# A change to a kernel

A Trainium2 kernel in Tile. Each change is traced through the code before it is run; then its result is given, and at the end why.

## The inputs

From the reference program:

~~~python
D_MODEL = 2048
BATCH = 1
SEQ = 256
DEPTH = 1
DEC_BATCH = 8
DEC_SEQ = 1
PAST_LEN = 2048
PAGE_SIZE = 128
D_MIX = D_MODEL
D_A = D_MIX // 2
D_B = D_MIX - D_A
H_A = 4
DK = D_A // H_A
DV = D_A // H_A
G_B = 8
CONV_W = 3
D_FF = 5504
CHUNK = 64
GATE_CAP = 15.0
EPS = 1e-6
D_IN_TOT = 4 * D_A + 2 * H_A + 3 * D_B
kernel_name = "hymba_mlstm_shortconv_macaron_step"
_drawn_inputs = setup_inputs
def setup_inputs(seed: int = 0) -> dict:
    key = jax.random.key(seed)
    ks = iter(jax.random.split(key, 32))
    f32 = jnp.float32
    def nrm(shape, scale):
        return jax.random.normal(next(ks), shape, f32) * scale
    def gain(shape):
        return 1.0 + nrm(shape, 0.05)
    b_in = jax.random.normal(next(ks), (DEPTH, H_A), f32) * 0.1
    b_fg = 3.0 + jax.random.normal(next(ks), (DEPTH, H_A), f32) * 0.1
    return {
        "x_prompt": nrm((BATCH, SEQ, D_MODEL), 1.0),
        "x_sample": nrm((DEC_BATCH, DEC_SEQ, D_MODEL), 1.0),
        "state_mlstm_C": nrm((DEPTH, DEC_BATCH, H_A, DK, DV), 0.1),
        "state_mlstm_n": nrm((DEPTH, DEC_BATCH, H_A, DK), 0.1),
        "state_mlstm_m": nrm((DEPTH, DEC_BATCH, H_A), 1.0),
        "state_conv": nrm((DEPTH, DEC_BATCH, CONV_W - 1, D_B), 1.0),
        "norm_ffn1": gain((DEPTH, D_MODEL)),
        "ffn1_gate": nrm((DEPTH, D_MODEL, D_FF), D_MODEL ** -0.5),
        "ffn1_up": nrm((DEPTH, D_MODEL, D_FF), D_MODEL ** -0.5),
        "ffn1_down": nrm((DEPTH, D_FF, D_MODEL), D_FF ** -0.5),
        "norm_mix": gain((DEPTH, D_MODEL)),
        "w_in": nrm((DEPTH, D_MODEL, D_IN_TOT), D_MODEL ** -0.5),
        "b_gates": jnp.concatenate([b_in, b_fg], axis=-1),
        "conv_w": nrm((DEPTH, CONV_W, D_B), CONV_W ** -0.5),
        "conv_b": nrm((DEPTH, D_B), 0.02),
        "norm_mlstm": gain((DEPTH, D_A)),
        "norm_conv": gain((DEPTH, D_B)),
        "w_out": nrm((DEPTH, D_MIX, D_MODEL), D_MIX ** -0.5),
        "norm_ffn2": gain((DEPTH, D_MODEL)),
        "ffn2_gate": nrm((DEPTH, D_MODEL, D_FF), D_MODEL ** -0.5),
        "ffn2_up": nrm((DEPTH, D_MODEL, D_FF), D_MODEL ** -0.5),
        "ffn2_down": nrm((DEPTH, D_FF, D_MODEL), D_FF ** -0.5),
        "norm_final": gain((D_MODEL,)),
    }
def setup_inputs(seed=0):
    import zlib
    import numpy as np
    out = dict(_drawn_inputs(seed))
    spreads = {}
    factors = {'conv_b': 4.82, 'norm_mlstm': 3.775, 'norm_ffn2': 3.65}
    for name, (base, spread) in spreads.items():
        noise = np.random.default_rng([zlib.crc32(name.encode()), seed]).standard_normal(out[name].shape)
        drawn = base * np.exp(spread * noise) if base else spread * noise
        out[name] = __import__('jax').numpy.asarray(drawn.astype(out[name].dtype))
    for name, factor in factors.items():
        out[name] = (out[name] * factor).astype(out[name].dtype)
    return out
~~~

## The kernel

This version passes the check below. Parts that the changes do not touch are left out, as marked.

~~~python
from contextlib import ExitStack
import concourse.bass as bass
import concourse.tile as tile
from concourse import mybir
from concourse.masks import make_identity
from concourse._compat import with_exitstack
F32 = mybir.dt.float32
F32R = mybir.dt.float32r
F16 = mybir.dt.float16
AF = mybir.ActivationFunctionType
ALU = mybir.AluOpType
D = 2048
KB = D // 128
SEQ = 256
NS = 8
T = SEQ + NS
DFF = 5504
NFB = DFF // 128
# ... lines 19 to 24 left out
WK = 8
WARM = 29
SW, SX, S3 = 2.0**14, 2.0**8, 2.0**8
SA = {"1": 2.0**9, "2": 2.0**7}
SEEN = 16
# ... lines 30 to 32 left out
SPANS = [slice(128, T), slice(0, 128)]
# ... lines 34 to 36 left out
SEVEN = list(range(7, 22, 3)) + list(range(22, NFB, 3))
TH = T // 2
# ... lines 39 to 47 left out
MIX_ORDER = "h0 c0 h1 c1 c2 h2 c3 c4 h3 c5 c6 c7 o0 o1 o2 o3 o4 o5 o6 o7".split()
# ... lines 49 to 51 left out
def weight_plan(a, apart=()):
    plan = []
    def add(key, src, n, m=128):
        parts = -(-n // WK)
        cut = [n * i // parts for i in range(parts + 1)]
        for k0, k1 in zip(cut, cut[1:]):
            plan.append((key, src[:, k0:k1, :], k1 - k0, m, 1))
    def ffn(layer, first):
        gu, d = a[f"w{layer}gu"], a[f"w{layer}d"]
        for half, blocks in enumerate(HALVES):
            for j in blocks:
                if j >= first and j not in apart:
                    add((layer, "g", j), gu[j, 0], KB)
                    add((layer, "u", j), gu[j, 1], KB)
            for db in range(KB):
                b0, b1 = blocks[0], blocks[-1] + 1
                add((layer, "d", half, db), d[db][:, b0:b1, :], b1 - b0)
    four = a["w1gu"][0:2].rearrange("j g p k m -> p (j g) k m")
    for k0, nk, j0, nj in FIRST:
        plan.append(("four", four[:, j0 : j0 + nj, k0 : k0 + nk, :], nj * nk, 128, nj))
    ffn("1", 2)
    add("gates", a["wg"], KB, 64)
    for item in MIX_ORDER:
        for b in mix_blocks(item):
            add(("in", b), a["win"][b], KB)
    half = KB // 2
    for k0 in (0, half):
        for db in range(2):
            add(("out", db), a["wout"][db][:, k0 : k0 + half], half)
    for db in range(2, KB):
        add(("out", db), a["wout"][db], KB)
    ffn("2", 0)
    return plan
def hymba_step(tc: tile.TileContext, a: dict):
    nc = tc.nc
    with tc.tile_pool(name="shared", bufs=1) as pool:
# ... lines 88 to 96 left out
        with tc.If(again == 0, preferred_fallthrough_block=False, label="held") as held:
            pass
        with held.Else():
            step(tc, a, shared)
@with_exitstack
def step(ctx: ExitStack, tc: tile.TileContext, a: dict, shared, bad=None):
# ... lines 103 to 105 left out
    half_size = bad is not None
    PART = F16 if half_size else F32R
    sw, sx, s3 = (SW, SX, S3) if half_size else (1.0, 1.0, 1.0)
    sa = SA if half_size else {"1": 1.0, "2": 1.0}
    AHEAD = 5 if half_size else 2
    queue = nc.gpsimd if half_size else nc.sync
    side = nc.gpsimd if half_size else nc.vector
    const = ctx.enter_context(tc.tile_pool(name="const", bufs=1))
    hpool = ctx.enter_context(tc.tile_pool(name="hpool", bufs=1))
    xpool = ctx.enter_context(tc.tile_pool(name="xpool", bufs=1))
    wpool = ctx.enter_context(tc.tile_pool(name="wpool", bufs=3))
    tmp = ctx.enter_context(tc.tile_pool(name="tmp", bufs=2))
    psum = ctx.enter_context(tc.tile_pool(name="psum", bufs=4, space=PSUM))
# ... lines 119 to 121 left out
    for kb in range(0, KB, 2):
        t = hpool.tile([128, 2, T], F32, name=f"h{kb}", tag=f"h{kb}")
        hpair.append(t)
        h += [t[:, 0, :], t[:, 1, :]]
    bg = const.tile([64, 1], F32, name="bg")
    queue.dma_start(bg, a["bg"])
# ... lines 128 to 130 left out
    if half_size:
# ... lines 132 to 138 left out
    if half_size:
        for _ in range(WARM):
            idle = psum.tile([128, 512], F32, tag="ps", name="idle", bufs=8)
# ... lines 142 to 145 left out
    for n, g in ((D, 1.0 / (sw * sx)), (D, 1.0), (HD, 1.0), (128, 1.0)):
# ... lines 147 to 150 left out
    if half_size:
        gains = const.tile([128, V_FIN], F32, name="gains")
    if half_size:
# ... lines 154 to 159 left out
    plan = weight_plan(a, SEVEN if half_size else ())
    ready = []
    def high(dst, src, scale=1.0):
        if half_size or not isinstance(scale, float):
            nc.scalar.activation(dst, src, AF.Copy, scale=scale)
        else:
            nc.scalar.copy(dst, src)
    def low(dst, src, hi, scale=1.0):
        hi = hi if half_size else hi.bitcast(F32)
        if half_size or not isinstance(scale, float):
            nc.vector.scalar_tensor_tensor(
                dst, src, scale, hi, op0=ALU.mult, op1=ALU.subtract
            )
        else:
            nc.vector.tensor_tensor(dst, src, hi, op=ALU.subtract)
    def fetch():
        if not plan:
            return
        key, src, n, m, several = plan.pop(0)
        raw = wpool.tile([128, WK, 128], F32, tag="wraw", name="wraw", bufs=AHEAD + 1)[:, :n, :m]
        dst = raw.rearrange("p (f k) m -> p f k m", f=several) if several > 1 else raw
        nc.sync.dma_start(dst, src)
        hi = wpool.tile([128, WK, 128], PART, tag="whi", name="whi", bufs=AHEAD + 1)
        lo = wpool.tile([128, WK, 128], PART, tag="wlo", name="wlo", bufs=AHEAD + 1)
# ... lines 184 to 195 stand in the diff
    def tick(step=None):
        if step is None:
            seq[0] = int(seq[0]) + 1
        else:
            seq[0] += step
        for fn, args in agenda.pop(seq[0], []):
            fn(*args)
    def bank():
        return psum.tile([128, 512], F32, tag="ps", name="ps", bufs=8)
    def three(ps, wh, wl, xk, first, last):
        nc.tensor.matmul(ps, wh, xk[:, 0, :], start=first, stop=False)
        nc.tensor.matmul(ps, wh, xk[:, 1, :], start=False, stop=False)
        nc.tensor.matmul(ps, wl, xk[:, 0, :], start=False, stop=last)
    def product(key, x, order, m=128):
        tick()
# ... lines 211 to 217 stand in the diff
            for i in range(n):
                three(
# ... lines 220 to 288 stand in the diff
            return lambda k: forms[k][:, :, n]
        work = (
            (p, 1, lambda k: x[k][:, :, left]), (p, 0, lambda k: x[k + 8][:, :, left]),
            (r, 0, form(3)),
        )
        if c == 1:
            work = (
                (q, 0, lambda k: x[k][:, :, right]), (q, 2, form(1)), (q, 1, form(0)),
                (p, 2, form(2)),
            )
        for f, (ps, col, b) in enumerate(work):
            out = ps[:, col * TH : (col + 1) * TH]
            for k in range(8):
                for term, (w, part) in enumerate(((hi, 0), (hi, 1), (lo, 0))):
                    nc.tensor.matmul(
                        out, w[:, f, k, :], b(k)[:, part, :], start=(k + term == 0),
                        stop=(k == 7 and term == 2),
                    )
            if f == 1:
                tick(0.5)
    def product_beside(key, x):
# ... lines 310 to 316 stand in the diff
            for k in range(0, n, 4):
                for term, (w, part) in enumerate(((hi, 0), (hi, 1), (lo, 0))):
                    for c in range(4):
                        nc.tensor.matmul(
                            ps[32 * c : 32 * c + 32], w[:, k + c, :32],
                            x[k0 + k + c][:, part, :], start=(k0 + k + term == 0),
                            stop=(k0 + k + 4 == KB and term == 2), tile_position=(0, 32 * c),
                        )
            if k0 + n < KB:
                fetch()
        return ps
    def products2(keys, x, order):
        ps = [bank()[:, :T] for _ in keys]
        k = 0
# ... lines 331 to 337 stand in the diff
                for i in range(n):
                    three(
                        ps[j], hi[:, i, :], lo[:, i, :], x[order[k + i]], k + i == 0,
                        k + i == len(order) - 1,
                    )
                fetch()
                if j == 0:
                    tick(0.5)
            k += n
        return ps
    def products_by_span(keys, x, order, spans):
        if len(spans) == 1:
            for key in keys:
                yield key, spans[0], product(key, x, order)
            return
        held = {key: [] for key in keys}
        for _ in range(len(ready) + len(plan)):
            if not ready:
                fetch()
            tile_ = ready.pop(0)
            held[tile_[0]].append(tile_)
            fetch()
        for cols in spans:
            for key in keys:
# ... lines 362 to 364 left out
                for n_, (_, hi, lo, n) in enumerate(held[key]):
                    for i in range(n):
                        three(
                            ps, hi[:, i, :], lo[:, i, :], x[order[k]][:, :, cols], k == 0,
                            k == len(order) - 1,
# ... lines 370 to 373 left out
                yield key, cols, ps
    def products4(x, ahead):
        ps = [bank()[:, :T] for _ in range(4)]
        ahead(FIRST[0])
        fetch()
        for g, (k0, nk, j0, nj) in enumerate(FIRST):
# ... lines 380 to 382 left out
            else:
                while len(ready) < AHEAD + 1:
                    fetch()
            _, hi, lo, _ = ready.pop(0)
            for n, (w, part) in enumerate(((hi, 0), (hi, 1), (lo, 0))):
# ... lines 388 to 394 left out
    def t264(tag, bufs=2, p=128):
        return tmp.tile([p, T], F32, tag=tag, name=tag, bufs=bufs)
    def split(dst, src, scale):
        high(dst[:, 0, :], src, scale)
        low(dst[:, 1, :], src, dst[:, 0, :], scale)
    stat = squares = None
    stats, norms, verdicts = [], [], []
    if half_size:
# ... lines 403 to 405 left out
        twins = const.tile([128, 2, 2 * len(SEVEN)], F32, name="twins")
        twin = iter(range(2 * len(SEVEN)))
    def watch(ps, rows=None):
        if half_size:
            j, n = len(stats), ps.shape[-1]
            stats.append(j)
            for r in rows or [slice(0, 128)]:
                nc.vector.tensor_reduce(
                    stat[r, j : j + 1], ps[r, n - SEEN : n], axis=mybir.AxisListType.X,
                    op=ALU.add, apply_absolute_value=True,
                )
    def watch_norm(ssum):
        if half_size:
            j = 2 * len(norms)
            norms.append(j)
            for i, op in enumerate((ALU.min, ALU.add)):
                nc.vector.tensor_reduce(
                    squares[:, j + i : j + i + 1], ssum, axis=mybir.AxisListType.X, op=op
                )
    def judge_pairs(pairs):
        one, other = pairs[:, 0], pairs[:, 1]
        n = one.shape[-1]
        ok = tmp.tile([128, 3, n], F32, tag="okp", name="okp", bufs=1)
# ... lines 429 to 440 left out
        nc.vector.tensor_reduce(all_ok, ok, axis=mybir.AxisListType.XY, op=ALU.min)
        verdicts.append(all_ok)
    def judge(x, bounds):
        n = x.shape[-1]
        ok = tmp.tile([128, NSTAT], F32, tag="ok", name="ok", bufs=1)[:, :n]
# ... lines 446 to 450 left out
        nc.vector.tensor_reduce(all_ok, ok, axis=mybir.AxisListType.X, op=ALU.min)
        verdicts.append(all_ok)
    def rsqrt(out, ssum, n, g=1.0, later=False):
        s = rs[n, g]
        w = ssum.shape[-1]
        narrow = w <= NS
        def part(tag):
            if narrow:
                return tmp.tile([128, NS], F32, tag=tag + "8", name=tag + "8", bufs=2)
            return t264(tag, 1)
        y = part("rs_y")
        nc.scalar.activation(
            y[:, :w], ssum, AF.Abs_reciprocal_sqrt, bias=eps[n, g], scale=1.0 / (n * s * s)
        )
        def newton():
# ... lines 466 to 469 left out
            nc.vector.scalar_tensor_tensor(
                q[:, :w], ssum, n * EPS, q[:, :w], op0=ALU.add, op1=ALU.mult
            )
            nc.vector.scalar_tensor_tensor(
                out, q[:, :w], 3.0 * n * s * s, y[:, :w], op0=ALU.add, op1=ALU.mult
# ... lines 475 to 478 left out
    def column_sums(*src):
        ps = bank()[:, : src[0].shape[-1]]
        for i, s in enumerate(src):
            nc.tensor.matmul(ps, ones, s, start=(i == 0), stop=(i == len(src) - 1))
        return ps
    class Norm:
        def __init__(self, tag, col):
            self.tag, self.col, self.x, self.acc = tag, col, [None] * KB, None
            self.forms = []
        def block(self, kb):
            self.cut(kb)
            self.square(kb)
        def cut(self, kb):
            x = xpool.tile([128, 2, T], PART, tag=f"x{kb}", name=f"x{self.tag}{kb}")
            gain = gains[:, self.col + kb : self.col + kb + 1]
            if half_size and self.col == V_N1 and kb == 0:
                nc.vector.tensor_scalar(
                    x[:, 0, :], h[0], vecs[:, self.col : self.col + 1], sx, op0=ALU.mult,
                    op1=ALU.mult,
                )
                nc.vector.tensor_scalar_mul(gains, vecs[:, :V_FIN], sx)
                low(x[:, 1, :], h[0], x[:, 0, :], gain)
            else:
                split(x, h[kb], gain)
# ... lines 503 to 522 stand in the diff
            side.tensor_tensor(sq, h[kb], h[kb], op=ALU.mult)
            if new:
                self.acc = sq
            else:
                side.tensor_tensor(self.acc, self.acc, sq, op=ALU.add)
        def square_pairs(self, pool, pairs):
            for i in pairs:
                sq = pool.tile([128, 2, T], F32, tag=f"f{i}", name=f"sq{i}")
                nc.scalar.activation(sq, hpair[i], AF.Square)
                if i == 0:
                    self.acc = sq
                else:
                    nc.vector.tensor_tensor(self.acc, self.acc, sq, op=ALU.add)
                if i == KB // 2 - 1:
                    acc = t264("acc", 1)
                    nc.vector.tensor_tensor(acc, self.acc[:, 0], self.acc[:, 1], op=ALU.add)
                    self.acc = acc
        def finish_span(self, cols, *rest):
            self.ssum = column_sums(self.acc[:, cols], *rest)
            newton = rsqrt(self.r[:, cols], self.ssum, D, later=True)
            if half_size:
                j = len(stats)
                stats.append(j)
                nc.scalar.activation(
                    t264("ta")[:, : cols.stop - cols.start], self.ssum, AF.Copy, scale=2.0**10,
                    accum_out=stat[:, j : j + 1],
                )
            return newton
        def finish(self, *rest):
            self.r = t264("rstd", 1)
            self.ssum = column_sums(self.acc, *rest)
            rsqrt(self.r, self.ssum, D, 1.0 / (sw * sx))
            at(2, watch_norm, self.ssum)
    def ffn(layer, norm, done, start=None, end=None):
        with ExitStack() as stack:
            apool = stack.enter_context(tc.tile_pool(name=f"act_{norm.tag}", bufs=1))
            norm.fpool = fpool = stack.enter_context(
                tc.tile_pool(name=f"forms_{norm.tag}", bufs=1)
            )
            early = {}
            def gate_up(j, which):
                return early.pop((j, which), None) or product((layer, which, j), norm.x, range(KB))
            first = True
            seven = {}
# ... lines 567 to 601 stand in the diff
                        order += [("seven", i, j, 0)]
                    elif half_size and j - 2 in SEVEN:
                        order += [("seven", i - 2, j - 2, 1), ("one", i, j, 0)]
                    else:
                        order += [("one", i, j, 0)]
                for kind, i, j, c in order:
# ... lines 608 to 614 stand in the diff
                    if first and start is not None:
                        ps4 = start()
                        for n, ps in enumerate(ps4):
                            early[n // 2, "gu"[n % 2]] = ps
                        for step, pairs in ((0, (0, 1, 2)), (1, (3, 4)), (1.5, (5, 6)), (2, (7,))):
                            at(step, norm.square_pairs, fpool, pairs)
                        tick(0)
                        for which in "gu":
# ... lines 623 to 629 stand in the diff
                        first = False
                    zg = t264("ta")
                    nc.vector.tensor_tensor(zg, pg, norm.r, op=ALU.mult)
                    watch(pg)
                    sg = t264("tb")
                    nc.scalar.activation(sg, zg, AF.Silu)
                    pu = gate_up(j, "u")
                    zu = t264("tc")
                    nc.vector.tensor_tensor(zu, pu, norm.r, op=ALU.mult)
# ... lines 639 to 644 stand in the diff
                        h[db], ps, 0.5 / (sw * sa[layer]), h[db], op0=ALU.mult, op1=ALU.add
                    )
                    if half == 1:
                        done(db)
                    watch(ps)
                if apart:
                    keys = [(layer, "d", half, db) for db in range(KB - apart, KB)]
                    end(keys, act, list(blocks), 0.5 / (sw * sa[layer]))
    n1 = Norm("1", V_N1)
    def ahead(part):
        k0, n, j0, _ = part
        if j0 == 0:
            if k0:
                nc.sync.dma_start(
                    hpair[k0 // 2][:, k0 % 2 : k0 % 2 + n, :], a["xt"][:, k0 : k0 + n, :]
                )
            for kb in range(k0, k0 + n):
                n1.cut(kb)
# ... lines 663 to 668 stand in the diff
        bank=bank, at=at, tick=tick, queue=queue, side=side,
        beyond=beyond, half_size=half_size,
        watch=watch, high=high, low=low, PART=PART, s3=s3,
        out_scale=1.0 / (sw * s3),
    ))
    nf = Norm("f", V_FIN)
    spans = SPANS if half_size else [slice(0, T)]
    nf.r = t264("rstd", 1)
    def gained(kb, cols):
        gain = vecs[:, V_FIN + kb : V_FIN + kb + 1]
        nc.scalar.activation(h[kb][:, cols], h[kb][:, cols], AF.Copy, scale=gain)
    def done(kb):
        nf.square(kb)
        gained(kb, slice(0, T))
    def scaled(i, cols, dma):
        t = hpair[i][:, :, cols]
        r = nf.r[:, cols].unsqueeze(1).to_broadcast([128, 2, cols.stop - cols.start])
# ... lines 686 to 688 left out
    def end(keys, act, order, scale):
        sums, late = [], []
        def early_span(cols, sums):
            nf.finish_span(cols, *sums)()
# ... lines 693 to 695 left out
            late.append(cols)
        for key, cols, ps in products_by_span(keys, act, order, spans):
            db = key[-1]
            t = h[db][:, cols]
            nc.vector.scalar_tensor_tensor(t, ps, scale, t, op0=ALU.mult, op1=ALU.add)
            sq = t264("sq")[:, : cols.stop - cols.start]
            nc.vector.tensor_tensor(sq, t, t, op=ALU.mult)
            sums.append(sq)
            if cols is spans[0]:
# ... lines 705 to 707 left out
            elif cols is not spans[-1]:
                at(1.5, early_span, cols, sums)
                sums = []
        newton = nf.finish_span(cols, *sums)
# ... lines 712 to 717 left out
    def judge_early():
        early.append(len(stats))
        judge(stat[:, : early[0]], SUMS)
        judge(squares, SQUARES)
        judge(twins.rearrange("p g n -> p (g n)"), SUMS)
        judge_pairs(twins)
    def judge_late():
        late = stat[:, early[0] : len(stats)]
        n = len(stats) - early[0]
        ok = tmp.tile([128, 2, n], F32, tag="ok", name="ok", bufs=1)
# ... lines 728 to 737 left out
    if half_size:
# ... lines 739 to 743 left out
    if half_size:
# ... lines 745 to 748 left out
        tc.mark_branch_hint_location("held", "LikelyTaken", engines=BRANCHING)
        tc.no_sync_barrier()
    for i in range(1 + half_size, NP):
        scaled(i, cols, queues[i])
def mix(tc, a, nm, n2, h, e):
    nc = tc.nc
    const, tmp, psum, vecs, zeros, ones = (
        e["const"], e["tmp"], e["psum"], e["vecs"], e["zeros"], e["ones"])
    ident, bg = e["ident"], e["bg"]
    product, split, rsqrt, column_sums, t264 = (
        e["product"], e["split"], e["rsqrt"], e["column_sums"], e["t264"])
    bank, at, tick, queue, side = e["bank"], e["at"], e["tick"], e["queue"], e["side"]
    watch, high, low, PART = e["watch"], e["high"], e["low"], e["PART"]
    all_k = range(KB)
    def project(b, out=None, tag="ta"):
        ps = product(("in", b), nm.x, all_k)
        z = out if out is not None else t264(tag)
# ... lines 766 to 769 left out
    keep = outer.enter_context(tc.tile_pool(name="keep", bufs=1))
    x3 = [None] * 16
    for cb in range(8):
        x3[8 + cb] = keep.tile([128, 2, T], PART, tag=f"yb{cb}", name=f"yb{cb}")
    ha = [keep.tile([128, 2, T], F32, tag=f"ha{i}", name=f"ha{i}") for i in range(NH)]
    inner = ExitStack()
    mp = inner.enter_context(tc.tile_pool(name="mixp", bufs=1))
    def gates_scaled():
        nc.vector.tensor_tensor(zg, psg, nm.r[:64], op=ALU.mult)
        watch(psg, [slice(0, 4), slice(32, 36)])
    zg = t264("ta", p=64)
    if e["half_size"]:
        rows64 = mp.tile([128, 64], F32, name="rows64")
        nc.vector.memset(rows64, 0.0)
        for g in range(2):
            nc.vector.tensor_reduce(
                rows64[:, 32 * g : 32 * g + 16],
                ident.rearrange("p (c g r) -> p g r c", c=4, g=2)[:, g],
                axis=mybir.AxisListType.X, op=ALU.add,
            )
        beside = e["product_beside"]("gates", nm.x)
        parts = t264("tb")
        nc.scalar.copy(parts, beside)
        psg = bank()[:64, :T]
        def gates_add():
            nm.finish()
            nc.tensor.matmul(psg, rows64, parts, start=True, stop=True)
# ... lines 797 to 804 left out
    gl = mp.tile([64, T], F32, name="gl")
    la, lb, lc = (t264(tag, p=64) for tag in ("sq", "tc", "yc"))
    f = slice(32, 64)
# ... lines 808 to 817 left out
    queue.dma_start(m0, a["m0"])
    buf = mp.tile([128, 8, NS, 2], F32, name="buf")
    queue.dma_start(buf, a["conv0"])
    ua = mp.tile([128, 8, SEQ + 2 + 3 * NS], F32, name="ua")
    uas = ua[:, :, SEQ + 2 :].rearrange("p c (b j) -> p c b j", j=3)
    side.memset(ua[:, :, 0:2], 0.0)
    at(2, lambda: side.tensor_copy(uas[:, :, :, 0:2], buf))
# ... lines 825 to 835 left out
    def gates_series():
        for n in (13, 11, 9, 7, 5, 3):
            nc.vector.scalar_tensor_tensor(
                lc[f], lc[f], 1.0 / n, lb[f], op0=ALU.add, op1=ALU.mult
            )
    def gates_rows():
        nc.vector.scalar_tensor_tensor(lc[f], lc[f], 1.0, la[f], op0=ALU.add, op1=ALU.mult)
        nc.vector.tensor_scalar_min(lb[f], gl[f], 0.0)
        nc.vector.scalar_tensor_tensor(gl[f], lc[f], -2.0, lb[f], op0=ALU.mult, op1=ALU.add)
        nc.vector.tensor_copy(rows[:, 0, :], gl[32:36, :SEQ])
        nc.vector.tensor_tensor_scan(
            rows[:, 1, :], rows[:, 0, :], gl[0:4, :SEQ], 0.0, op0=ALU.add, op1=ALU.max
        )
        queue.dma_start(drows, rows)
        queue.dma_start(a["m_p"], rows[:, 1, SEQ - 1 : SEQ])
    def gates_by_token():
        pst = bank()
        for sb in range(2):
            nc.tensor.transpose(
                pst[:, 64 * sb : 64 * sb + 64], gl[:, 128 * sb : 128 * sb + 128], ident[:64, :64]
            )
        nc.tensor.transpose(pst[:8, 128:192], gl[:, SEQ:T], ident[:64, :64])
        for sb in range(2):
            nc.tensor.transpose(
                pst[:, 192 + 4 * sb : 196 + 4 * sb], rows[:, 1, 128 * sb : 128 * sb + 128],
# ... lines 861 to 870 left out
        nc.vector.tensor_tensor(mi, gs[:, 32:36], m0, op=ALU.add)
        nc.vector.tensor_tensor(ms, mi, gs[:, 0:4], op=ALU.max)
        nc.vector.tensor_tensor(si, mi, ms, op=ALU.subtract)
        nc.vector.tensor_tensor(wi, gs[:, 0:4], ms, op=ALU.subtract)
        nc.scalar.activation(sm[:, 2:4, :], sm[:, 2:4, :], AF.Exp)
        nc.scalar.activation(em, ms, AF.Exp, scale=-1.0)
        queue.dma_start(dsi, si)
        queue.dma_start(sib, dsi.partition_broadcast(128))
        queue.dma_start(a["m_s"], ms)
    for n, fn in (
        (2, gates_cap), (3, gates_log), (3, gates_series), (4, gates_rows), (5.5, gates_by_token)
    ):
        at(n, fn)
    class Head:
        def __init__(self, hd):
            self.hd = hd
            self.n = mp.tile([8, HD], F32, tag="n", name="n")
            queue.dma_start(self.n, a["n0"][:, hd])
# ... lines 889 to 897 left out
            for n, b in enumerate(head_blocks(hd)):
                t = mp.tile([128, T], F32, tag=f"qkv{n}", name="qkv", bufs=2)
                qkv.append(project(b, out=t))
# ... lines 901 to 926 left out
            at(13.5, self.norm)
            at(14.5, self.scale)
        def load_decays(self):
            self.bc = mp.tile([128, 2, SEQ], F32, tag="bc", name="bc", bufs=1)
            queue.dma_start(self.bc, drows[self.hd].partition_broadcast(128))
        def mask_log_f(self):
            self.ex = []
            for sb in range(2):
                w = SEQ - 128 * sb
                x = mp.tile([128, w], F32, tag=f"ex{sb}", name="ex", bufs=2)
                if e["half_size"]:
                    nc.gpsimd.affine_select(
                        x, self.bc[:, 0, 128 * sb :], pattern=[[1, w]], compare_op=ALU.is_gt,
                        fill=0.0, base=0, channel_multiplier=-1,
                    )
                else:
                    nc.vector.tensor_tensor(
                        x, self.bc[:, 0, 128 * sb :], e["beyond"][:, :w], op=ALU.mult
                    )
                self.ex.append(x)
        def decays(self):
            for sb, x in enumerate(self.ex):
                w = SEQ - 128 * sb
                nc.vector.tensor_tensor_scan(
                    x, x, zeros[:, :w], icol[:, sb, self.hd : self.hd + 1],
                    op0=ALU.add, op1=ALU.add,
                )
                nc.vector.tensor_tensor(x, x, self.bc[:, 1, 128 * sb :], op=ALU.subtract)
# ... lines 955 to 957 left out
        def mask_decays(self):
            for x in self.ex:
                if e["half_size"]:
# ... lines 961 to 968 left out
        def scores(self):
            self.ps = ps = bank()
            for sb in range(2):
                w = SEQ - 128 * sb
                for i in range(2):
                    nc.tensor.matmul(
                        ps[:, 256 * sb : 256 * sb + w],
                        self.k[i][:, 128 * sb : 128 * sb + 128], self.q[i][:, 128 * sb : SEQ],
                        start=(i == 0), stop=(i == 1),
                    )
        def weigh(self):
            self.p = []
            for sb in range(2):
                w = SEQ - 128 * sb
                t = mp.tile([128, w], F32, tag=f"p{sb}", name="p")
                nc.vector.scalar_tensor_tensor(
                    t, self.ps[:, 256 * sb : 256 * sb + w], 1.0 / 16.0, self.ex[sb],
                    op0=ALU.mult, op1=ALU.mult,
                )
                self.p.append(t)
        def by_token(self):
            self.pk, self.pv = pk, pv = bank(), bank()
            for sb in range(2):
                for i in range(2):
                    c = slice(256 * sb + 128 * i, 256 * sb + 128 * i + 128)
                    s = slice(128 * sb, 128 * sb + 128)
                    nc.tensor.transpose(pk[:, c], self.k[i][:, s], ident)
                    nc.tensor.transpose(pv[:, c], self.v[i][:, s], ident)
        def keys_values(self):
            pk, pv = self.pk, self.pv
            self.vt = vt = mp.tile([128, 2, HD + 1], F32, tag="vt", name="vt")
            side.memset(vt[:, :, HD : HD + 1], 1.0)
            self.kt = kt = mp.tile([128, 2, HD], F32, tag="kt", name="kt")
            for sb in range(2):
                w = SEQ - 128 * sb
                nc.vector.tensor_scalar(
                    kt[:, sb, :], pk[:, 256 * sb : 256 * sb + 256],
                    self.ex[sb][:, w - 1 : w], 1.0 / 16.0, op0=ALU.mult, op1=ALU.mult,
                )
            nc.scalar.copy(vt[:, :, :HD], pv.rearrange("p (s c) -> p s c", s=2))
        def outputs(self):
            self.po = [bank()[:, : HD + 1] for _ in range(2)]
            for tb, po in enumerate(self.po):
                for sb in range(tb + 1):
                    c = 128 * (tb - sb)
                    nc.tensor.matmul(
                        po, self.p[sb][:, c : c + 128], self.vt[:, sb, :],
                        start=(sb == 0), stop=(sb == tb),
                    )
        def size(self):
            self.den = mp.tile([128, 2], F32, tag="den", name="den", bufs=2)
            for tb, po in enumerate(self.po):
                nc.scalar.activation(self.den[:, tb : tb + 1], po[:, HD : HD + 1], AF.Abs)
# ... lines 1022 to 1024 left out
        def spread(self):
            self.ss = ss = mp.tile([128, 2], F32, tag="ss", name="ss", bufs=2)
            for tb, po in enumerate(self.po):
                junk = mp.tile([128, HD], F32, tag="jkh", name="jkh")
                nc.scalar.activation(
                    junk, po[:, :HD], AF.Square, scale=self.den[:, tb : tb + 1],
                    accum_out=ss[:, tb : tb + 1],
                )
        def root(self):
            self.rt = mp.tile([128, 2], F32, tag="rt", name="rt", bufs=2)
# ... lines 1035 to 1149 left out
        def norm(self):
            self.rs = mp.tile([128, NS], F32, tag="rs8", name="rs8")
            sums = column_sums(self.sq[:, 0, :], self.sq[:, 1, :])
# ... lines 1153 to 1159 left out
    class Conv:
# ... lines 1161 to 1202 left out
        def sums(self):
# ... lines 1204 to 1211 left out
        def high(self):
            high(x3[8 + self.cb][:, 0, :], self.y, e["s3"])
        def low(self):
            t = x3[8 + self.cb]
            low(t[:, 1, :], self.y, t[:, 0, :], e["s3"])
    class Gate:
        def __init__(self, ob):
            self.ob = ob
            self.z = project(O + ob, tag="zo" if e["half_size"] else "ta")
            steps = (1, 1.5, 2, 2) if ob == last[-1] else (1.5, 2, 2.5, 3)
# ... lines 1222 to 1250 left out
    with tc.tile_pool(name="x3a", bufs=1, reuse_waits="tile") as x3p:
# ... lines 1252 to 1262 left out
        order = list(range(8, 16)) + list(range(8))
# ... lines 1264 to 1276 left out
def kernel(**inputs):
# ... lines 1278 to 1294 left out
    order = list(range(8, 16)) + list(range(8))
# ... lines 1296 to 1340 left out
~~~

## The check

Each version is built for the chip and then run in the instruction-level simulator with its race detector on. The run must end, and the outputs must be finite and agree with the reference within bounds. A version can fail by a data race, a semaphore race, a deadlock, NaN or inf, wrong values, a read of memory that it has not written, or a refusal by the build. The simulator fills memory that was never written with NaN and refuses most reads of bytes that still belong to an earlier tile. Tile gives a tile its slot at its first write; tiles of one tag take their slots in the order in which the code first writes them, while other ready work may be reordered; a deadlock over slots is found when the kernel is built.

## Change 1, to the kernel above

~~~diff
--- before.py
+++ after.py
@@ -184,12 +184,23 @@
         pairs = [(raw, (hi, lo), slice(0, m))]
         if half_size and key == "gates":
             pairs = [(raw[:, :, 32 * g :], (hi, lo), slice(16 * g, 16 * g + 16)) for g in (0, 1)]
+        lows = []
         for src, (h_, l_), cols in pairs:
             h_, l_ = h_[:, :n, cols], l_[:, :n, cols]
             src = src[:, :, : cols.stop - cols.start]
             high(h_, src, sw)
-            low(l_, src, h_, sw)
-        ready.append((key, hi, lo, n))
+            lows.append((l_, src, h_, sw))
+        release()
+        held.append((lows, (key, hi, lo, n)))
+        if not lag[0]:
+            release()
+    held, lag = [], [False]
+    def release():
+        for lows, tile_ in held:
+            for x in lows:
+                low(*x)
+            ready.append(tile_)
+        held.clear()
     seq, agenda = [0], {}
     def at(delta, fn, *args):
         agenda.setdefault(int(seq[0]) + delta, []).append((fn, args))
@@ -211,7 +222,7 @@
         ps = bank()[:m, :T]
         k, half = 0, 0.5
         while k < len(order):
-            while plan and len(ready) < AHEAD:
+            while plan and len(ready) + len(held) < AHEAD:
                 fetch()
             got, hi, lo, n = ready.pop(0)
             assert got == key, (got, key)
@@ -220,69 +231,70 @@
                     ps, hi[:, i, :m], lo[:, i, :m], x[order[k]], k == 0, k == len(order) - 1
                 )
                 k += 1
-            if k < len(order):
+            if k < len(order) or lag[0]:
                 fetch()
-            if pieces:
-                next(pieces[0], None)
+            prepare_step()
             tick(half)
             half = 0
         return ps
-    pieces, formed = [], ([], [])
+    steps, step_no, step_end, formed = {}, [None], [0], {}
     def prepare(pool, layer):
         gu = a[f"w{layer}gu"]
+        ks = [slice(0, 4), slice(4, 8)]
+        raws = [None, None]
+        steps.clear()
+        step_no[0] = None
         def load(j, c):
-            raw = pool.tile([128, 4, 4, 128], F32, tag="raw", name="sraw", bufs=2)
+            raws[c] = raw = pool.tile([128, 4, 4, 128], F32, tag="raw", name="sraw", bufs=2)
             for g in range(2):
                 blocks = gu[j, g].rearrange("p (s k) m -> p s k m", s=2)
-                nc.sync.dma_start(raw[:, 2 * g : 2 * g + 2], blocks[:, :, 4 * c : 4 * c + 4, :])
-            return raw
-        raws = [load(SEVEN[0], c) for c in range(2)]
+                queue.dma_start(raw[:, 2 * g : 2 * g + 2], blocks[:, :, ks[c], :])
+        def blocks(j, c):
+            if c == 0:
+                formed[j, 0] = [
+                    pool.tile([128, 3, 8, 128], PART, tag=f"sa{i}", name=f"sa{i}")
+                    for i in range(2)
+                ]
+            high(formed[j, 0][0][:, :, ks[c]], raws[c][:, 0:3], sw)
+        def blocks_low(j, c):
+            hi, lo = formed[j, 0]
+            low(lo[:, :, ks[c]], raws[c][:, 0:3], hi[:, :, ks[c]], sw)
+        sums = [None]
+        def all_sums(j, c):
+            raw = raws[c]
+            if c == 0:
+                formed[j, 1] = [
+                    pool.tile([128, 4, 8, 128], PART, tag=f"sb{i}", name=f"sb{i}")
+                    for i in range(2)
+                ]
+            sums[0] = s = pool.tile([128, 4, 4, 128], F32, tag="ssum", name="ssum")
+            nc.vector.tensor_tensor(s[:, 2], raw[:, 2], raw[:, 3], op=ALU.add)
+            nc.vector.tensor_tensor(s[:, 3], s[:, 2], raw[:, 1], op=ALU.subtract)
+            nc.vector.tensor_tensor(
+                s[:, 0:2], raw[:, 0:4:2],
+                s[:, 3].unsqueeze(1).to_broadcast([128, 2, 4, 128]), op=ALU.subtract,
+            )
+            high(formed[j, 1][0][:, :, ks[c]], s, sw)
+        def sums_low(j, c):
+            hi, lo = formed[j, 1]
+            low(lo[:, :, ks[c]], sums[0], hi[:, :, ks[c]], sw)
         for n, j in enumerate(SEVEN):
-            after = SEVEN[n + 1 : n + 2]
-            while formed[0]:
-                yield
-            ahi, alo = (
-                pool.tile([128, 3, 8, 128], PART, tag=f"sa{i}", name=f"sa{i}") for i in range(2)
-            )
+            for s, fn, c in (
+                (2, blocks, 0), (3, blocks_low, 0), (3, blocks, 1), (4, blocks_low, 1),
+                (5, all_sums, 0), (6, sums_low, 0), (7, all_sums, 1), (8, sums_low, 1),
+            ):
+                steps.setdefault(8 * n + s - (3 if n == 0 else 0), []).append((fn, j, c))
             for c in range(2):
-                k = slice(4 * c, 4 * c + 4)
-                high(ahi[:, :, k], raws[c][:, 0:3], sw)
-                low(alo[:, :, k], raws[c][:, 0:3], ahi[:, :, k], sw)
-                if c == 0:
-                    yield
-            formed[0].append((ahi, alo))
-            for c in range(2):
-                k = slice(4 * c, 4 * c + 4)
-                raw = raws[c]
-                sums = pool.tile([128, 4, 4, 128], F32, tag="ssum", name="ssum")
-                nc.vector.tensor_tensor(sums[:, 2], raw[:, 2], raw[:, 3], op=ALU.add)
-                nc.vector.tensor_tensor(sums[:, 3], sums[:, 2], raw[:, 1], op=ALU.subtract)
-                yield
-                while formed[1]:
-                    yield
-                if c == 0:
-                    bhi, blo = (
-                        pool.tile([128, 4, 8, 128], PART, tag=f"sb{i}", name=f"sb{i}")
-                        for i in range(2)
-                    )
-                nc.vector.tensor_tensor(
-                    sums[:, 0:2], raw[:, 0:4:2],
-                    sums[:, 3].unsqueeze(1).to_broadcast([128, 2, 4, 128]), op=ALU.subtract,
-                )
-                high(bhi[:, :, k], sums, sw)
-                yield
-                low(blo[:, :, k], sums, bhi[:, :, k], sw)
-                if after:
-                    raws[c] = load(after[0], c)
-                if c == 0:
-                    yield
-            formed[1].append((bhi, blo))
-            yield
-    def chunk_by_seven(c, x, forms, banks):
+                s = -4 if n == 0 else 8 * n + (-2, -1)[c]
+                steps.setdefault(s, []).append((load, j, c))
+    def prepare_step():
+        if step_no[0] is not None and step_no[0] < step_end[0]:
+            for fn, j, c in steps.get(step_no[0], ()):
+                fn(j, c)
+            step_no[0] += 1
+    def chunk_by_seven(j, c, x, forms, banks):
         tick()
-        while not formed[c]:
-            next(pieces[0])
-        hi, lo = formed[c].pop(0)
+        hi, lo = formed.pop((j, c))
         p, q, r = banks
         left, right = slice(0, TH), slice(TH, T)
         def form(n):
@@ -310,7 +322,7 @@
         tick()
         ps = bank()[:, :T]
         for k0 in range(0, KB, WK):
-            while plan and len(ready) < AHEAD:
+            while plan and len(ready) + len(held) < AHEAD:
                 fetch()
             got, hi, lo, n = ready.pop(0)
             assert got == key and n == WK, (got, key, n)
@@ -331,7 +343,7 @@
         while k < len(order):
             tick()
             for j, key in enumerate(keys):
-                while plan and len(ready) < AHEAD:
+                while plan and len(ready) + len(held) < AHEAD:
                     fetch()
                 got, hi, lo, n = ready.pop(0)
                 assert got == key, (got, key)
@@ -503,20 +515,23 @@
             self.x[kb] = x
             return x
         def form(self, k):
-            b = tmp.tile([128, 4, TH], F32, tag="form_b", name="form_b", bufs=1)
-            t = tmp.tile([128, 4, TH], F32, tag="form_t", name="form_t", bufs=1)
+            b = tmp.tile([128, 7, TH], F32, tag="y7", name="form_b", bufs=1)
+            t = tmp.tile([128, 4, TH], F32, tag="form_t", name="form_t", bufs=2)
             for i, kb in enumerate((k + 8, k)):
                 nc.scalar.activation(
                     b[:, 2 * i : 2 * i + 2].rearrange("p s t -> p (s t)"), h[kb], AF.Copy,
                     scale=gains[:, self.col + kb : self.col + kb + 1],
                 )
-            nc.vector.tensor_tensor(t[:, 0:2], b[:, 1:4:2], b[:, 0:2], op=ALU.subtract)
-            nc.vector.tensor_tensor(t[:, 2], b[:, 3], t[:, 0], op=ALU.subtract)
-            nc.vector.tensor_tensor(t[:, 3], t[:, 2], b[:, 2], op=ALU.subtract)
+            side.tensor_tensor(t[:, 0:2], b[:, 1:4:2], b[:, 0:2], op=ALU.subtract)
+            side.tensor_tensor(t[:, 2], b[:, 3], t[:, 0], op=ALU.subtract)
+            side.tensor_tensor(t[:, 3], t[:, 2], b[:, 2], op=ALU.subtract)
+            self.parts = t
+        def form_split(self, k):
+            t = self.parts
             x = self.fpool.tile([128, 2, 4, TH], PART, tag=f"f{k}", name=f"f{k}")
             high(x[:, 0], t)
-            low(x[:, 1], t, x[:, 0])
             self.forms.append(x)
+            at(0.5 if seq[0] == int(seq[0]) else 1, low, x[:, 1], t, x[:, 0])
         def square(self, kb):
             new = self.acc is None
             sq = t264("acc", 1) if new else t264("sq")
@@ -567,35 +582,42 @@
             def activated(j, i, zu, sg):
                 nc.vector.tensor_tensor(zu, zu, sg, op=ALU.mult)
                 act[j] = t = apool.tile([128, 2, T], PART, tag=f"a{i}", name=f"a{i}")
-                split(t, zu, sa[layer])
+                high(t[:, 0, :], zu, sa[layer])
+                rest = t[:, 1, :], zu, t[:, 0, :], sa[layer]
+                if lag[0] and j < blocks[-1] - 2:
+                    at(1.5, low, *rest)
+                else:
+                    low(*rest)
             def by_seven(j, i):
                 p, q, r = (b[:, : 3 * TH].rearrange("p (n t) -> p n t", n=3) for b in seven[j])
                 m1 = tmp.tile([128, TH], F32, tag="m1", name="m1", bufs=1)
                 nc.scalar.copy(m1, p[:, 0])
                 y = tmp.tile([128, 7, TH], F32, tag="y7", name="y7", bufs=1)
+                z = y[:, 0:4].rearrange("p (g s) t -> p g (s t)", g=2)
+                sg = t264("tb")
                 def twice(v):
                     return v.unsqueeze(1).to_broadcast([128, 2, TH])
-                nc.vector.tensor_tensor(y[:, 0:5:4], p[:, 1:3], twice(m1), op=ALU.add)
-                nc.vector.tensor_tensor(y[:, 5:7], q[:, 1:3], twice(y[:, 4]), op=ALU.add)
-                nc.vector.tensor_tensor(y[:, 1:4:2], q[:, 0:2], y[:, 5:7], op=ALU.add)
-                nc.vector.tensor_tensor(y[:, 2], y[:, 6], r[:, 0], op=ALU.subtract)
-                n = next(twin)
-                nc.vector.tensor_reduce(
-                    twins[:, :, n], y[:, 1:4:2, TH - SEEN :], axis=mybir.AxisListType.X,
-                    op=ALU.add, apply_absolute_value=True,
-                )
-                z = y[:, 0:4].rearrange("p (g s) t -> p g (s t)", g=2)
-                nc.vector.tensor_tensor(
-                    z, z, norm.r.unsqueeze(1).to_broadcast([128, 2, T]), op=ALU.mult
-                )
-                sg = t264("tb")
-                nc.scalar.activation(sg, z[:, 0], AF.Silu)
-                activated(j, i, z[:, 1], sg)
+                def halves():
+                    nc.vector.tensor_tensor(y[:, 0:5:4], p[:, 1:3], twice(m1), op=ALU.add)
+                    nc.vector.tensor_tensor(y[:, 5:7], q[:, 1:3], twice(y[:, 4]), op=ALU.add)
+                    nc.vector.tensor_tensor(y[:, 1:4:2], q[:, 0:2], y[:, 5:7], op=ALU.add)
+                    nc.vector.tensor_tensor(y[:, 2], y[:, 6], r[:, 0], op=ALU.subtract)
+                    nc.vector.tensor_reduce(
+                        twins[:, :, next(twin)], y[:, 1:4:2, TH - SEEN :],
+                        axis=mybir.AxisListType.X, op=ALU.add, apply_absolute_value=True,
+                    )
+                    nc.vector.tensor_tensor(
+                        z, z, norm.r.unsqueeze(1).to_broadcast([128, 2, T]), op=ALU.mult
+                    )
+                    nc.scalar.activation(sg, z[:, 0], AF.Silu)
+                at(1, halves)
+                at(2, activated, j, i, z[:, 1], sg)
             if half_size:
                 spool = stack.enter_context(tc.tile_pool(name=f"seven_{norm.tag}", bufs=1))
-                pieces[:] = [prepare(spool, layer)]
+                prepare(spool, layer)
             for half, blocks in enumerate(HALVES):
                 act = {}
+                step_end[0] = 8 * len(SEVEN) + 8
                 order = []
                 for i, j in enumerate(blocks):
                     if half_size and j in SEVEN:
@@ -608,7 +630,7 @@
                     if kind == "seven":
                         if c == 0:
                             seven[j] = [bank() for _ in range(3)]
-                        chunk_by_seven(c, norm.x, norm.forms, seven[j])
+                        chunk_by_seven(j, c, norm.x, norm.forms, seven[j])
                         if c == 1:
                             by_seven(j, i)
                         continue
@@ -623,7 +645,17 @@
                             early[2, which] = product((layer, which, 2), norm.x, range(KB))
                     if half_size and j == 3:
                         for k in range(8):
-                            at(k + 1, norm.form, k)
+                            if k:
+                                at((1.5, 2.5, 3, 4, 4.5, 5.5, 6)[k - 1], norm.form_split, k - 1)
+                            at((1, 1.5, 2.5, 3, 4, 4.5, 5.5, 6)[k], norm.form, k)
+                        at(6.5, norm.form_split, 7)
+                        for fn, *what in steps.pop(-4):
+                            fn(*what)
+                    if half_size and j == SEVEN[0] - 3:
+                        step_no[0] = -4
+                    if half_size and half == 0 and j == blocks[-1]:
+                        step_end[0] = step_no[0]
+                    lag[0] = half_size and j >= 3
                     pg = gate_up(j, "g")
                     if first:
                         norm.finish()
@@ -639,6 +671,10 @@
                     activated(j, i, zu, sg)
                     watch(pu)
                 apart = 2 if half == 1 and end is not None else 0
+                if half == 0 and half_size:
+                    step_end[0] += 4
+                lag[0] = False
+                release()
                 for db in range(KB - apart):
                     ps = product((layer, "d", half, db), act, list(blocks))
                     nc.vector.scalar_tensor_tensor(
@@ -663,6 +699,7 @@
     nm = Norm("m", V_MIX)
     ffn("1", n1, nm.block, lambda: products4(n1.x, ahead))
     n2 = Norm("2", V_N2)
+    step_no[0] = None
     mix(tc, a, nm, n2, h, dict(
         const=const, tmp=tmp, psum=psum, ident=ident, ones=ones, zeros=zeros, vecs=vecs, bg=bg,
         product=product, product_beside=product_beside, products2=products2, split=split, rsqrt=rsqrt, column_sums=column_sums, t264=t264,
~~~

### Trace

1. Diff hunks.
 - `fetch`: `low` calls are collected in `lows`, queued in `held`, and emitted by `release()`. `ready.append` moves there. Tags wraw/whi/wlo keep `AHEAD + 1` = 6 slots.
 - `product`: the fill test counts `held`, a fetch is added at the end when `lag[0]`, and `prepare_step()` replaces the generator.
 - `prepare`: a table `steps` keyed by step number. Tags raw (2), sa, sb and ssum (1) are as before, and loads go to `queue`.
 - `chunk_by_seven`: takes `j` and pops `formed[(j, c)]`.
 - `product_beside`, `products2`: count `held`.
 - `Norm.form`: `b` takes tag y7, form_t gets 2 slots, subtractions go to `side`, and `form_split` and a later `low` are split off.
 - `activated`: `low` may be put off by 1.5.
 - `by_seven`: `halves` at +1, `activated` at +2.
 - `ffn` loop: agenda times, `step_no`, `step_end`, `lag`, a release before the down products.
 - After `ffn("1")`: `step_no[0] = None`.

2. `fetch` and `release`. `held, lag` and `release` are bound after `def fetch` but in the same enclosing scope, before any printed call. Every fetch runs `release()` before appending, so `held` has at most one entry. Can `ready.pop(0)` meet an empty list with lag on? The loop fills until `len(ready) + len(held)` is 5, so `ready` has at least 4 while the plan lasts. Lag is on only in gate/up blocks, and down weights still follow in the plan. Before them come `lag[0] = False` and `release()`, so nothing stays in `held` when `plan` runs out. `products_by_span` has its own local `held` and runs with lag off, so each fetch fills `ready` at once. `products4` also runs with lag off, since `j >= 3` is false there.

3. Slots of whi with lag: after a pop 4 tiles wait, the popped one has had its matmuls emitted, and the fetch makes a sixth. Six slots hold it. `wlo` is first written in `release`, in queue order. The late `low` reads raw and hi, which depend on nothing later. No cycle.

4. Step arithmetic. `product` over 16 blocks uses 2 tiles, thus 2 steps; one block (g, u) is 4 steps. SEVEN is 7, 10, ..., 40, twelve entries. `step_no` = -4 at j=4: j=4 runs -4..-1, j=5 0..3, j=6 4..7. For n=0: load at -4, blocks(0) -1, blocks_low(0) and blocks(1) 0, blocks_low(1) 1, sums 2..5. Step -4 is taken out by `steps.pop(-4)` at j=3, so loads precede blocks and are not repeated. The chunk (7,0) comes at step 8, when both formed pairs are complete.

5. Middle trip, n=1: block 8 runs 8..11, chunk (7,1) comes at 12, block 9 runs 12..15, chunk (10,0) at 16. Blocks for 10 are at 10, 11, 12 and sums at 13..16. The sa pair is first written at 10, after chunk (7,0) read its predecessor. The sb pair is first written at 13, after chunk (7,1) at 12. `sums_low(10,1)` at 16 runs in block 11, before chunk (10,1) at 20. All low parts are written before use.

6. Raw buffers. `raws[0]` is replaced at 8n+6, after `all_sums` at 8n+5. `raws[1]` is replaced at 8n+7, the same step as `all_sums(j, 1)`. Which comes first? The outer loop inserts iteration n's `all_sums` before iteration n+1's `load`, so the list order is the safe one. `sums_low` reads `sums[0]`, not raw; each is used before the next `all_sums` rebinds it.

7. Half boundary. HALVES is left out; the split of SEVEN at 22 suggests 0..21 and 22..42. Chunk (19,0) is at 40, block 20 runs 40..43, chunk (19,1) at 44, block 21 sets `step_end` to 44 and runs none. Then `+= 4` gives 48 and the down products (22 blocks, 3 tiles) run 44..47. Chunk (22,0) at 48 needs steps 42, 43, 44: done. Chunk (22,1) at 52 needs up to 48: done in block 23. The sb pair for 22 starts at 45, after chunk (19,1). Last: chunk (40,0) at 96, needs 92; chunk (40,1) at 100, needs 96; `step_end` is 104. `prepare` resets table and counter for layer 2.

8. Forms. With base N at j=3, form 0 runs at N+1, split 0 and form 1 at N+1.5, split 1 and form 2 at N+2.5, split 2 and form 3 at N+3, ..., split 7 at N+6.5, with its low at N+7. Each split is registered ahead of the form that rebinds `self.parts`. All these keys are hit, since a product ticks N and N+0.5. Chunk (7,0) begins at N+9, so every form is whole.

9. Does form_t with 2 slots deadlock? `low` of t1 is put at N+3, appended after form 3, whose t3 wants t1's slot. So in code order t3's first write precedes t1's last reader. A cycle would need that reader to wait for t3. It reads t1 and x[:,0] of f1 and writes x[:,1], all on the vector queue and ready, and scheduling may place ready work ahead of a blocked write. The same holds for t3 against t5. No cycle closes.

10. Tag y7: `b` is [128,7,132] F32 like `y`. The last `b` is read at form 7, before the first `halves`. Only written parts of `b` (0..3) are read. Space: form_b loses 4·132·4 = 2112 bytes, form_t gains 2112. Operands of `side.tensor_tensor` are F32 in SBUF, which the Trainium skill's PSUM page permits for GpSimd since it bars only PSUM. `halves` reads PSUM on vector, one PSUM input each.

11. `by_seven`: called at M+0.5; `halves` fires at M+1 inside `tick()`, before that product's `bank()`, so bank order is as before. `activated` fires at M+2, in the up product of j+2. For 19 and 40 this precedes the down products and the `act` rebinding. Deferred `low`: j=18 ends its up product at X.5, key X+1.5, inside chunk (19,0). j=16 is at M+2, key M+3.5, also there. j=19: `19 < 19` is false, so it is immediate; likewise 20, 21. Every act low part is written before the down matmuls. `next(twin)` is taken 24 times out of 24.

12. Loads on the GpSimd queue: F32 to F32, [128, 2, 4, 128] on both sides, runs of 2 KiB, partition in dim 0. The semaphore ordering is generated. The whole-precision path has `lag` false and `step_no` None, and keeps its immediate lows.

13. Weighing. No step yields a missing write, a slot cycle, a size growth or an illegal operand. The riskiest access is the deferred `low` of form_t beside the two-slot rotation; it closes because that read depends on nothing behind t3. Next is the late act low, closed by `j < blocks[-1] - 2`. Remaining doubt lies in left-out lines such as HALVES. The forecast is a pass.

Verdict before the run: it passes the check (chance of passing: 82 in 100).

### Result

The version passed the check. It also gave the right result on a Trainium2 chip.

## Why change 1 passed

A near version deadlocked:

~~~text
DeadlockException: Deadlock detected!
Tile wraw_1010 (needed by I-1011, InstDMACopy from kernel.py::181) is waiting for a slot of tag 'wraw' (without tag= or offset=, a tile's tag is its name) of pool 'wpool' (bufs=6); all of that tag's slots are held by wraw_775, wraw_805, wraw_856, wraw_886, wraw_933, wraw_963.
Tile tc_758 (needed by I-759, InstTensorTensor from kernel.py::655) is waiting for a slot of tag 'tc' (without tag= or offset=, a tile's tag is its name) of pool 'tmp' (bufs=2); all of that tag's slots are held by tc_736, tc_747.
If the tiles on a line above must be live at the same time, raise bufs= for their tag or give some of them another tag.
[cut]
~~~

From that version to this one (the hunks that bear on the fault; 9 others are left out):

~~~diff
--- before.py
+++ after.py
@@ -581,5 +584,9 @@
                 act[j] = t = apool.tile([128, 2, T], PART, tag=f"a{i}", name=f"a{i}")
                 high(t[:, 0, :], zu, sa[layer])
-                at(1.5, low, t[:, 1, :], zu, t[:, 0, :], sa[layer])
+                rest = t[:, 1, :], zu, t[:, 0, :], sa[layer]
+                if lag[0] and j < blocks[-1] - 2:
+                    at(1.5, low, *rest)
+                else:
+                    low(*rest)
             def by_seven(j, i):
                 p, q, r = (b[:, : 3 * TH].rearrange("p (n t) -> p n t", n=3) for b in seven[j])
@@ -638,8 +646,15 @@
                     if half_size and j == 3:
                         for k in range(8):
-                            at(k + 1, norm.form, k)
-                    if half_size and j == SEVEN[0] - 2:
-                        step_no[0] = 0
-                    lag[0] = step_no[0] is not None
+                            if k:
+                                at((1.5, 2.5, 3, 4, 4.5, 5.5, 6)[k - 1], norm.form_split, k - 1)
+                            at((1, 1.5, 2.5, 3, 4, 4.5, 5.5, 6)[k], norm.form, k)
+                        at(6.5, norm.form_split, 7)
+                        for fn, *what in steps.pop(-4):
+                            fn(*what)
+                    if half_size and j == SEVEN[0] - 3:
+                        step_no[0] = -4
+                    if half_size and half == 0 and j == blocks[-1]:
+                        step_end[0] = step_no[0]
+                    lag[0] = half_size and j >= 3
                     pg = gate_up(j, "g")
                     if first:
~~~

The easiest place to break is the `tc` tag, which has two slots and holds `zu`. Blocks 0, 1 and 2 take their products from `early`, so `gate_up` ticks nothing and their three `activated` calls share one agenda time.

The near version put off every `low` in `activated` with `at(1.5, low, ...)`. Those readers of `zu` were therefore emitted only in block 3's gate product, after the third `zu` was first written. The message fits: `tc_758` waits for `tc_736` and `tc_747`, ids only 11 apart, with no matmul run between them. All six `wraw` slots are held as well. Likely their vector `low` readers stood behind the blocked I-759; the message does not name that link.

In this version `if lag[0] and j < blocks[-1] - 2:` defers only when `lag[0]` is true, and `lag[0] = half_size and j >= 3` keeps it false for blocks 0 to 2, so each `low` precedes the next `zu`. From block 3 on, an ordinary `zu` has its `low` emitted within 1.5 ticks, before a third is written. The deadlock message is consistent with the stated rule, that tiles of one tag take slots in code order, but that rule alone does not close the cycle: the `low` readers of `zu`, on vector too, also did not get ahead of the blocked I-759.

The trace in hindsight. The forecast was right, but no step examined the `tc` slots in blocks 0 to 2, the place that decided the near version. Step 11 checked only that the deferred `low` precedes the down products. Step 9 gives an unsound reason in "all on the vector queue and ready, and scheduling may place ready work ahead of a blocked write": in the near version the `low` readers of `zu` were on vector too and did not get ahead of the blocked I-759. Here the blocked first write of t3 is `side.tensor_tensor`, on GpSimd, while `low` of t1 is on vector. Likely that split of engines closes it, since the near run jammed where both were on vector. The same emission order occurs for t1/t3, t3/t5 and also t5/t7. The pass settles that no slot deadlock arises there. Step 7 rests on a guess at `HALVES`.

To carry over. When a tile's last reader is deferred to an agenda, count how many tiles of that tag are first written before the agenda next advances, especially in first iterations whose products were made early and tick nothing.
